# A change to a kernel

A Trainium2 kernel in Tile. Each change is traced through the code before it is run; then its result is given, and at the end why.

## The inputs

From the reference program:

~~~python
D_MODEL = 1024
BATCH = 1
SEQ = 2048
DEPTH = 1
D_MIX = D_MODEL
D_SSM = D_MIX // 2
D_CONV = D_MIX - D_SSM
SSM_GROUP = 16
N_SSM_GROUPS = D_SSM // SSM_GROUP
SSM_STATE = 64
CONV_HEAD_DIM = 64
N_CONV_HEADS = D_CONV // CONV_HEAD_DIM
CONV_WIDTH = 3
D_IN_PROJ = D_SSM + 3 * D_CONV
D_FF = 4 * D_MODEL
RMS_EPS = 1e-6
DT_MIN = 1e-3
DT_MAX = 1e-1
kernel_name = "hymba_s5_shortconv_sandwich_block"
_first_inputs = setup_inputs
_narrow_inputs = setup_inputs
~~~

The reference program's inputs, by name, type and shape:

~~~text
x: float32 [1, 2048, 1024]
g_pre_mix: float32 [1, 1024]
w_in: float32 [1, 1024, 2048]
lam_re: float32 [1, 32, 64]
lam_im: float32 [1, 32, 64]
log_dt: float32 [1, 32]
b_re: float32 [1, 32, 64, 16]
b_im: float32 [1, 32, 64, 16]
c_re: float32 [1, 32, 16, 64]
c_im: float32 [1, 32, 16, 64]
d_skip: float32 [1, 32, 16]
w_glu: float32 [1, 512, 512]
conv_w: float32 [1, 3, 512]
g_ssm_out: float32 [1, 512]
g_conv_out: float32 [1, 512]
w_out: float32 [1, 1024, 1024]
g_post_mix: float32 [1, 1024]
g_pre_mlp: float32 [1, 1024]
w_up: float32 [1, 1024, 4096]
w_down: float32 [1, 4096, 1024]
g_post_mlp: float32 [1, 1024]
~~~

## The kernel

This version passes the check below.

~~~python
import math
from contextlib import ExitStack
import concourse.bass as bass
import concourse.tile as tile
from concourse import mybir
from concourse._compat import with_exitstack
from concourse.masks import make_identity
F32 = mybir.dt.float32
F32R = mybir.dt.float32r
BF16 = mybir.dt.bfloat16
I32 = mybir.dt.int32
AF = mybir.ActivationFunctionType
ALU = mybir.AluOpType
PSUM = bass.MemoryType.PSUM
DRAM = bass.MemoryType.DRAM
P = 128
D = 1024
L = 2048
DM = 512
NG = 32
NS = 64
GH = 16
DFF = 4096
EPS = 1e-6
TC = 8
NCH = L // TC
BLK = 512
HALF = 1024
CB = BLK // TC
MAGIC = 1.5 * 2.0**23
MAGIC14 = 1.5 * 2.0 ** (23 - 14)
LN2_HI = 0.693359375
LN2_LO = 0.693147180559945309417 - LN2_HI
EXP_C = [1.0 / math.factorial(k) for k in range(1, 8)]
SIN_C = [(-1.0) ** k / math.factorial(2 * k + 1) for k in range(1, 7)]
COS_C = [(-1.0) ** k / math.factorial(2 * k) for k in range(1, 8)]
INV2PI = 0.15915494309189533577
INV_C1 = round(INV2PI * 2**14) / 2.0**14
INV_C2 = round((INV2PI - INV_C1) * 2**26) / 2.0**26
INV_C3 = INV2PI - INV_C1 - INV_C2
TWO_PI_BELOW = 6.283185
GELU_A = 1.0 / 0.044715
GELU_S = 2.0 * math.sqrt(2.0 / math.pi) * 0.044715
@with_exitstack
def block_kernel(
    ctx: ExitStack,
    tc: tile.TileContext,
    x: bass.AP,
    xt: bass.AP,
    w_u: bass.AP,
    w_cv: bass.AP,
    w_glu: bass.AP,
    w_out: bass.AP,
    w_up: bass.AP,
    w_down: bass.AP,
    lam_re: bass.AP,
    lam_im: bass.AP,
    log_dt: bass.AP,
    b_re: bass.AP,
    b_im: bass.AP,
    c_re: bass.AP,
    c_im: bass.AP,
    d_skip: bass.AP,
    g_pre_mix: bass.AP,
    g_ssm: bass.AP,
    g_conv: bass.AP,
    conv_w: bass.AP,
    g_post_mix: bass.AP,
    g_pre_mlp: bass.AP,
    g_post_mlp: bass.AP,
    out: bass.AP,
):
    nc = tc.nc
    V, A, G, T = nc.vector, nc.scalar, nc.gpsimd, nc.tensor
    def mm3(ps, lhs, rhs, start, stop):
        (lh, ll), (rh, rl) = lhs, rhs
        T.matmul(ps, lh, rh, start=start, stop=False)
        T.matmul(ps, lh, rl, start=False, stop=False)
        T.matmul(ps, ll, rh, start=False, stop=stop)
    ctx.enter_context(tc.manual_schedule(engines={mybir.EngineType.PE, mybir.EngineType.Pool}))
    const = ctx.enter_context(tc.tile_pool(name="const", bufs=1))
    dram = ctx.enter_context(tc.tile_pool(name="dram", bufs=1, space=DRAM))
    ident = const.tile([P, P], F32, name="ident")
    make_identity(nc, ident)
    ones = const.tile([P, P], F32, name="ones")
    G.memset(ones, 1.0)
    nhalf = const.tile([P, 8], F32, name="nhalf")
    G.memset(nhalf, -0.5)
    gpm = const.tile([P, 8], F32, name="gpm")
    nc.sync.dma_start(out=gpm, in_=g_pre_mix)
    rho = const.tile([P, 16], F32, name="rho")
    s2 = const.tile([P, 16], F32, name="s2")
    ztail = const.tile([P, 4, 2], F32, name="ztail")
    G.memset(ztail, 0.0)
    u_d = [dram.tile([8, P, NCH], F32, name=f"u_d{q}") for q in range(4)]
    y_d = [dram.tile([8, P, NCH], F32, name=f"y_d{q}") for q in range(4)]
    yc_d = [dram.tile([P, L], F32, name=f"yc_d{i}") for i in range(4)]
    x1_d = [dram.tile([P, D], F32, name=f"x1_d{t}") for t in range(16)]
    def rstd(dst, src, n, inv, tmp):
        G.tensor_scalar(tmp[:, :n], src, inv, EPS, op0=ALU.mult, op1=ALU.add)
        G.tensor_tensor(dst, tmp[:, :n], nhalf[:, :n], op=ALU.pow)
    pa = ExitStack()
    pl = ExitStack()
    prm = pl.enter_context(tc.tile_pool(name="prm", bufs=1, reuse_waits="tile"))
    ssm = pl.enter_context(tc.tile_pool(name="ssm", bufs=1, reuse_waits="tile"))
    act = pa.enter_context(tc.tile_pool(name="act", bufs=1, side="right", reuse_waits="tile"))
    psA = pa.enter_context(tc.tile_pool(name="psA", bufs=1, space=PSUM))
    def ps_tile(tag, shape=(P, BLK)):
        return psA.tile(list(shape), F32, name=tag, bufs={"mm": 4, "S": 1, "Y": 1, "pr": 2}[tag])
    def wrk():
        return act.tile([P, BLK], F32, name="wrk", bufs=6)
    def raw_tile():
        return act.tile([P, BLK], F32, name="raw", bufs=6)
    xt_v = xt.rearrange("(k p) t -> p k t", p=P)
    xb = {}
    rb = act.tile([P, 4, BLK], F32, name="rb", bufs=1)
    sqa = {}
    def load_x_k(blk, k, sums):
        raw = raw_tile()
        nc.sync.dma_start(out=raw, in_=xt_v[:, k, blk * BLK:(blk + 1) * BLK])
        h = act.tile([P, BLK], F32R, name="xh", bufs=16)
        l = act.tile([P, BLK], F32R, name="xl", bufs=16)
        A.activation(h, raw, AF.Copy, scale=gpm[:, k:k + 1])
        V.scalar_tensor_tensor(l, raw, gpm[:, k:k + 1], h.bitcast(F32), op0=ALU.mult, op1=ALU.subtract)
        xb.setdefault(blk, {})[k] = (h, l)
        if sums:
            sum_x_k(blk, k, raw)
        return raw
    def sum_x_k(blk, k, raw):
        if k == 0:
            sqa[blk] = wrk()
            A.activation(sqa[blk], raw, AF.Square)
        else:
            s = wrk()
            A.activation(s, raw, AF.Square)
            V.tensor_tensor(sqa[blk], sqa[blk], s, op=ALU.add)
    def split(dst_h, dst_l, raw, eng):
        A.activation(dst_h, raw, AF.Copy)
        eng.tensor_tensor(dst_l, raw, dst_h.bitcast(F32), op=ALU.subtract)
    def load_w(src, eng):
        raw = raw_tile()
        nc.sync.dma_start(out=raw, in_=src)
        h = act.tile([P, DM], F32R, name="wh", bufs=8)
        l = act.tile([P, DM], F32R, name="wl", bufs=8)
        split(h, l, raw, eng)
        return h, l
    def load_cv(ct):
        a, b = (load_w(w_cv[ct][:, j, :], V) for j in range(2))
        return [(w[0][:, P * k:P * k + P], w[1][:, P * k:P * k + P]) for w in (a, b) for k in range(4)]
    def proj(ps, w, blk):
        for k in range(8):
            mm3(ps, w[k], xb[blk][k], k == 0, k == 7)
    pss = {}
    def rho_ss(blk):
        p = ps_tile("pr", (P, 4))
        for t in range(4):
            T.matmul(p[:, t:t + 1], sqa[blk][:, t * P:(t + 1) * P], ones[:, 0:1], start=True, stop=True)
        tmp = act.tile([P, 4], F32, name="rtmp", bufs=2)
        V.tensor_scalar(tmp, p, 1.0 / D, EPS, op0=ALU.mult, op1=ALU.add)
        G.tensor_tensor(rho[:, 4 * blk:4 * blk + 4], tmp, nhalf[:, :4], op=ALU.pow)
    def rho_bc(blk):
        p = ps_tile("pr")
        for t in range(4):
            dg = act.tile([P, P], F32, name="dg", bufs=2)
            G.tensor_scalar(dg, ident, rho[:, 4 * blk + t:4 * blk + t + 1], 1.0, op0=ALU.mult, op1=ALU.mult)
            T.matmul(p[:, t * P:(t + 1) * P], ones, dg, start=True, stop=True)
        A.activation(rb[:, blk, :], p, AF.Copy)
    def u_out(q, blk, ps):
        ut = wrk().rearrange("p (s c) -> p s c", s=8)
        V.tensor_tensor(ut, ps.rearrange("p (c s) -> p s c", s=8),
                        rb[:, blk, :].rearrange("p (c s) -> p s c", s=8), op=ALU.mult)
        nc.sync.dma_start(out=u_d[q][:, :, blk * CB:(blk + 1) * CB].rearrange("s p c -> p s c"), in_=ut)
    def t16(name, n=16):
        return prm.tile([P, n], F32, name=name)
    _tmp = [0]
    def tmp16():
        _tmp[0] += 1
        return prm.tile([P, 16], F32, name="ptmp", bufs=10)
    def vexp(dst, src, scale=1.0):
        xs = tmp16()
        V.tensor_scalar(xs, src, scale, 88.7, op0=ALU.mult, op1=ALU.min)
        V.tensor_scalar(xs, xs, -88.0, None, op0=ALU.max)
        k = tmp16()
        V.tensor_scalar(k, xs, 1.0 / math.log(2.0), MAGIC, op0=ALU.mult, op1=ALU.add)
        V.tensor_scalar(k, k, MAGIC, 127.0, op0=ALU.subtract, op1=ALU.min)
        r = tmp16()
        V.scalar_tensor_tensor(r, k, -LN2_HI, xs, op0=ALU.mult, op1=ALU.add)
        V.scalar_tensor_tensor(r, k, -LN2_LO, r, op0=ALU.mult, op1=ALU.add)
        q = tmp16()
        V.tensor_scalar(q, r, EXP_C[6], None, op0=ALU.mult)
        for i in range(5, -1, -1):
            V.scalar_tensor_tensor(q, q, EXP_C[i], r, op0=ALU.add, op1=ALU.mult)
        ki = prm.tile([P, 16], I32, name="ki", bufs=2)
        V.tensor_scalar(ki, k, 127.0, float(2**23), op0=ALU.add, op1=ALU.mult)
        V.scalar_tensor_tensor(dst, q, 1.0, ki.bitcast(F32), op0=ALU.add, op1=ALU.mult)
    pm = {}
    def ssm_params():
        ld = lambda ap, n: cl(ap, n)
        def cl(ap, name, shape=(P, 16)):
            t = prm.tile(list(shape), F32, name=name)
            nc.sync.dma_start(out=t, in_=ap)
            return t
        lr = cl(lam_re, "lr")
        li = cl(lam_im, "li")
        ldt = cl(log_dt, "ldt")
        Br = cl(b_re, "br", (P, 16, GH))
        Bi = cl(b_im, "bi", (P, 16, GH))
        Cr = cl(c_re, "cr", (P, 16, GH))
        Ci = cl(c_im, "ci", (P, 16, GH))
        dsk = cl(d_skip, "dsk", (GH, NG))
        dt = t16("dt")
        vexp(dt, ldt)
        lrdt = t16("lrdt")
        V.tensor_tensor(lrdt, lr, dt, op=ALU.mult)
        w = t16("w")
        V.tensor_tensor(w, li, dt, op=ALU.mult)
        mag = t16("mag")
        vexp(mag, lrdt)
        r8 = t16("r8")
        vexp(r8, lrdt, 8.0)
        wh = t16("whi")
        V.tensor_scalar(wh.bitcast(I32), w.bitcast(I32), -4096, None, op0=ALU.bitwise_and)
        wl = t16("wlo")
        V.tensor_tensor(wl, w, wh, op=ALU.subtract)
        t1 = t16("t1")
        V.tensor_scalar(t1, wh, INV_C1, None, op0=ALU.mult)
        n1 = tmp16()
        V.tensor_scalar(n1, t1, MAGIC, MAGIC, op0=ALU.add, op1=ALU.subtract)
        f1 = t16("f1")
        V.tensor_tensor(f1, t1, n1, op=ALU.subtract)
        e = t16("e")
        V.tensor_scalar(e, w, INV_C3, None, op0=ALU.mult)
        V.scalar_tensor_tensor(e, wl, INV_C2, e, op0=ALU.mult, op1=ALU.add)
        V.scalar_tensor_tensor(e, wh, INV_C2, e, op0=ALU.mult, op1=ALU.add)
        V.scalar_tensor_tensor(e, wl, INV_C1, e, op0=ALU.mult, op1=ALU.add)
        al = t16("al")
        n2 = tmp16()
        V.tensor_tensor(al, f1, e, op=ALU.add)
        V.tensor_scalar(n2, al, MAGIC, MAGIC, op0=ALU.add, op1=ALU.subtract)
        V.tensor_tensor(f1, f1, n2, op=ALU.subtract)
        V.tensor_tensor(al, f1, e, op=ALU.add)
        h = t16("h")
        V.tensor_scalar(h, al, math.pi, None, op0=ALU.mult)
        z = t16("z")
        V.tensor_tensor(z, h, h, op=ALU.mult)
        sp = tmp16()
        V.tensor_scalar(sp, z, SIN_C[5], None, op0=ALU.mult)
        for i in range(4, -1, -1):
            V.scalar_tensor_tensor(sp, sp, SIN_C[i], z, op0=ALU.add, op1=ALU.mult)
        sh = t16("sh")
        V.scalar_tensor_tensor(sh, sp, 1.0, h, op0=ALU.add, op1=ALU.mult)
        cp = tmp16()
        V.tensor_scalar(cp, z, COS_C[6], None, op0=ALU.mult)
        for i in range(5, -1, -1):
            V.scalar_tensor_tensor(cp, cp, COS_C[i], z, op0=ALU.add, op1=ALU.mult)
        sn = t16("sn")
        V.scalar_tensor_tensor(sn, cp, 1.0, sh, op0=ALU.add, op1=ALU.mult)
        V.tensor_scalar(sn, sn, 2.0, None, op0=ALU.mult)
        cs = t16("cs")
        V.tensor_tensor(cs, sh, sh, op=ALU.mult)
        V.tensor_scalar(cs, cs, -2.0, 1.0, op0=ALU.mult, op1=ALU.add)
        pr = prm.tile([P, 16, 9], F32, name="powr")
        pi = prm.tile([P, 16, 9], F32, name="powi")
        V.memset(pr[:, :, 0:1], 1.0)
        V.memset(pi[:, :, 0:1], 0.0)
        V.tensor_tensor(pr[:, :, 1], mag, cs, op=ALU.mult)
        V.tensor_tensor(pi[:, :, 1], mag, sn, op=ALU.mult)
        for m in (1, 2, 4):
            n = m
            ar = pr[:, :, m:m + 1].to_broadcast([P, 16, n])
            ai = pi[:, :, m:m + 1].to_broadcast([P, 16, n])
            src_r, src_i = pr[:, :, 1:1 + n], pi[:, :, 1:1 + n]
            ta = prm.tile([P, 16, 4], F32, name="ta")
            tb = prm.tile([P, 16, 4], F32, name="tb")
            V.tensor_tensor(ta[:, :, :n], src_r, ar, op=ALU.mult)
            V.tensor_tensor(tb[:, :, :n], src_i, ai, op=ALU.mult)
            V.tensor_tensor(pr[:, :, 1 + m:1 + m + n], ta[:, :, :n], tb[:, :, :n], op=ALU.subtract)
            ta = prm.tile([P, 16, 4], F32, name="ta")
            tb = prm.tile([P, 16, 4], F32, name="tb")
            V.tensor_tensor(ta[:, :, :n], src_r, ai, op=ALU.mult)
            V.tensor_tensor(tb[:, :, :n], src_i, ar, op=ALU.mult)
            V.tensor_tensor(pi[:, :, 1 + m:1 + m + n], ta[:, :, :n], tb[:, :, :n], op=ALU.add)
        den = t16("den")
        d2 = tmp16()
        V.tensor_tensor(den, lr, lr, op=ALU.mult)
        V.tensor_tensor(d2, li, li, op=ALU.mult)
        V.tensor_tensor(den, den, d2, op=ALU.add)
        V.reciprocal(den, den)
        nr = t16("nr")
        V.tensor_scalar(nr, pr[:, :, 1], 1.0, None, op0=ALU.subtract)
        ni = pi[:, :, 1]
        cr_ = t16("coefr")
        ci_ = t16("coefi")
        ta_ = tmp16()
        tb_ = tmp16()
        V.tensor_tensor(ta_, nr, lr, op=ALU.mult)
        V.tensor_tensor(tb_, ni, li, op=ALU.mult)
        V.tensor_tensor(ta_, ta_, tb_, op=ALU.add)
        V.tensor_tensor(cr_, ta_, den, op=ALU.mult)
        tc_ = tmp16()
        td_ = tmp16()
        V.tensor_tensor(tc_, ni, lr, op=ALU.mult)
        V.tensor_tensor(td_, nr, li, op=ALU.mult)
        V.tensor_tensor(tc_, tc_, td_, op=ALU.subtract)
        V.tensor_tensor(ci_, tc_, den, op=ALU.mult)
        Bbr = prm.tile([P, 16, GH], F32, name="bbr")
        Bbi = prm.tile([P, 16, GH], F32, name="bbi")
        crb = cr_.unsqueeze(2).to_broadcast([P, 16, GH])
        cib = ci_.unsqueeze(2).to_broadcast([P, 16, GH])
        tA = ssm.tile([P, 16, GH], F32, name="tA", tag="big", bufs=7)
        tB = ssm.tile([P, 16, GH], F32, name="tB", tag="big", bufs=7)
        G.tensor_tensor(tA, Br, crb, op=ALU.mult)
        G.tensor_tensor(tB, Bi, cib, op=ALU.mult)
        G.tensor_tensor(Bbr, tA, tB, op=ALU.subtract)
        G.tensor_tensor(tA, Bi, crb, op=ALU.mult)
        G.tensor_tensor(tB, Br, cib, op=ALU.mult)
        G.tensor_tensor(Bbi, tA, tB, op=ALU.add)
        yield
        wr = prm.tile([P, 16, 8], F32, name="pwr")
        wi = prm.tile([P, 16, 8], F32, name="pwi")
        for s in range(8):
            G.tensor_copy(wr[:, :, s], pr[:, :, 7 - s])
            G.tensor_copy(wi[:, :, s], pi[:, :, 7 - s])
        pn = prm.tile([P, 16, 9], F32, name="pown")
        G.tensor_scalar(pn, pr, -1.0, 0.0, op0=ALU.mult, op1=ALU.add)
        fpad = []
        for i in range(4):
            fpad.append([prm.tile([P, 2, 9, GH], F32, name=f"F{i}{r}") for r in range(2)])
            for t in fpad[-1]:
                G.memset(t, 0.0)
        q1 = t16("q1")
        q2 = t16("q2")
        f8 = tmp16()
        n8 = tmp16()
        V.tensor_scalar(f8, f1, 8.0, None, op0=ALU.mult)
        V.tensor_scalar(n8, f8, MAGIC, MAGIC, op0=ALU.add, op1=ALU.subtract)
        V.tensor_tensor(f8, f8, n8, op=ALU.subtract)
        V.tensor_scalar(q1, f8, MAGIC14, MAGIC14, op0=ALU.add, op1=ALU.subtract)
        V.tensor_tensor(q2, f8, q1, op=ALU.subtract)
        V.scalar_tensor_tensor(q2, e, 8.0, q2, op0=ALU.mult, op1=ALU.add)
        io = prm.tile([P, 32], F32, name="iota")
        G.iota(io[:, 0:16], pattern=[[1, 16]], base=0, channel_multiplier=0,
               allow_small_or_imprecise_dtypes=True)
        G.iota(io[:, 16:32], pattern=[[16, 16]], base=0, channel_multiplier=0,
               allow_small_or_imprecise_dtypes=True)
        iob = io.unsqueeze(1).to_broadcast([P, 16, 32])
        ang = ssm.tile([P, 16, 32], F32, name="ang", tag="big", bufs=7)
        ang2 = ssm.tile([P, 16, 32], F32, name="ang2", tag="big", bufs=7)
        ang3 = ssm.tile([P, 16, 32], F32, name="ang3", tag="big", bufs=7)
        V.tensor_tensor(ang, iob, q1.unsqueeze(2).to_broadcast([P, 16, 32]), op=ALU.mult)
        V.tensor_tensor(ang2, iob, q2.unsqueeze(2).to_broadcast([P, 16, 32]), op=ALU.mult)
        V.tensor_tensor(ang3, ang, ang2, op=ALU.add)
        V.tensor_scalar(ang3, ang3, MAGIC, MAGIC, op0=ALU.add, op1=ALU.subtract)
        V.tensor_tensor(ang, ang, ang3, op=ALU.subtract)
        V.tensor_tensor(ang, ang, ang2, op=ALU.add)
        V.tensor_scalar(ang, ang, 0.5, -0.5, op0=ALU.min, op1=ALU.max)
        rs_ = prm.tile([P, 16, 32], F32, name="rots")
        rc_ = prm.tile([P, 16, 32], F32, name="rotc")
        A.activation(rs_, ang, AF.Sin, scale=TWO_PI_BELOW)
        A.activation(ang2, ang, AF.Abs)
        hpi = prm.tile([P, 1], F32, name="hpi")
        G.memset(hpi, math.pi / 2)
        A.activation(rc_, ang2, AF.Sin, scale=-TWO_PI_BELOW, bias=hpi)
        toep = []
        for i in range(2):
            t = prm.tile([P, 4, P], F32, name=f"toep{i}")
            G.memset(t, 0.0)
            toep.append(t)
        pm.update(r8=r8, Bbr=Bbr, Bbi=Bbi, Cr=Cr, Ci=Ci, dsk=dsk, wr=wr, wi=wi, pr=pr, pi=pi,
                  pn=pn, F=fpad, rs=rs_, rc=rc_, toep=toep)
    def cmul(eng, dst, ar, ai, br, bi, shape, tag, an=None, parts=((0, P),)):
        def tmp():
            return ssm.tile(list(shape), F32, name=tag, bufs=2)
        a, b = tmp(), tmp()
        eng.tensor_tensor(a, ar, br, op=ALU.mult)
        eng.tensor_tensor(b, ai, bi, op=ALU.mult)
        for i, (p0, p1) in enumerate(parts):
            eng.tensor_tensor(dst(0, i), a[p0:p1], b[p0:p1], op=ALU.subtract)
        a, b = tmp(), tmp()
        eng.tensor_tensor(a, ar if an is None else an, bi, op=ALU.mult)
        eng.tensor_tensor(b, ai, br, op=ALU.mult)
        for i, (p0, p1) in enumerate(parts):
            eng.tensor_tensor(dst(1, i), a[p0:p1], b[p0:p1], op=ALU.add if an is None else ALU.subtract)
    Wt, Ft, Ut, Tp, Xs, rot = {}, {}, {}, {}, {}, {}
    Gt = {}
    def prep_v(j):
        sh = [P, 8, GH]
        g = [ssm.tile(sh, F32, name=f"G{i}", bufs=2) for i in range(2)]
        cmul(G, lambda r, i: g[r],
             pm["wr"][:, j, :].unsqueeze(2).to_broadcast(sh),
             pm["wi"][:, j, :].unsqueeze(2).to_broadcast(sh),
             pm["Bbr"][:, j, :].unsqueeze(1).to_broadcast(sh),
             pm["Bbi"][:, j, :].unsqueeze(1).to_broadcast(sh), sh, "gtmp")
        Gt[j] = g
        sh = [P, 9, GH]
        f = pm["F"][j % 4]
        bc = lambda t: t[:, j, :].unsqueeze(2).to_broadcast(sh)
        cmul(G, lambda r, a: f[r][64 * a:64 * a + 64, a, :, :], bc(pm["pr"]), bc(pm["pi"]),
             pm["Cr"][:, j, :].unsqueeze(1).to_broadcast(sh),
             pm["Ci"][:, j, :].unsqueeze(1).to_broadcast(sh), sh, "ftmp", an=bc(pm["pn"]),
             parts=((0, 64), (64, P)))
        Ft[j] = f
    def prep_pe(p):
        for j in (2 * p, 2 * p + 1):
            pt = ps_tile("pr", (P, 2, P))
            for r in range(2):
                T.transpose(pt[:, r, :], Gt[j][r].rearrange("p s h -> p (s h)"), ident)
            W = ssm.tile([P, 2, P], F32, name="W", bufs=4)
            A.activation(W, pt, AF.Copy)
            Wt[j] = W
        pk = ps_tile("pr", (P, 4, P))
        for g in range(4):
            j, a = 2 * p + g // 2, g % 2
            for r, b in enumerate(("Bbr", "Bbi")):
                T.matmul(pk[:GH, g, :], pm[b][:, j, :], Ft[j][r][:, a, 0:8, :].rearrange("p k h -> p (k h)"),
                         start=r == 0, stop=r == 1)
        Ksb = ssm.tile([GH, 4, P], F32, name="Ksb", bufs=1)
        A.activation(Ksb, pk[:GH], AF.Copy)
        for g in range(4):
            V.scalar_tensor_tensor(Ksb[:, g, 0:GH], ident[:GH, :GH], pm["dsk"][:, 4 * p + g:4 * p + g + 1],
                                   Ksb[:, g, 0:GH], op0=ALU.mult, op1=ALU.add)
        toep = pm["toep"][p % 2]
        for s in range(8):
            nc.sync.dma_start(out=toep[16 * s:16 * s + 16, :, 16 * s:], in_=Ksb[:, :, 0:P - 16 * s])
        Tp[p] = toep
    def load_u(p):
        U = ssm.tile([P, 4, NCH], F32, name="U", bufs=2)
        q, g0 = p // 2, 4 * (p % 2)
        uv = u_d[q].rearrange("s (g h) c -> g s h c", h=GH)
        for g in range(4):
            nc.sync.dma_start(out=U[:, g, :], in_=uv[g0 + g])
        Ut[p] = U
    def rotation(j):
        sh = [P, 16, 16]
        t = [ssm.tile(sh, F32, name=f"rot{i}", bufs=2) for i in range(2)]
        lo = lambda n: pm[n][:, j, 0:16].unsqueeze(1).to_broadcast(sh)
        hi = lambda n: pm[n][:, j, 16:32].unsqueeze(2).to_broadcast(sh)
        cmul(G, lambda r, i: t[r], hi("rc"), hi("rs"), lo("rc"), lo("rs"), sh, "rtmp_")
        rot[j] = t
    def big():
        return ssm.tile([P, 2, NCH], F32, name="big", bufs=7)
    def ssm_s(j):
        U, W = Ut[j // 2], Wt[j]
        S = ps_tile("S", (P, 2, NCH))
        for r in range(2):
            for a in range(2):
                T.matmul(S[64 * a:64 * a + 64, r, :], W[:, r, 64 * a:64 * a + 64],
                         U[:, 2 * (j % 2) + a, :], start=True, stop=True)
        cs, sn = (t.rearrange("p a b -> p (a b)").unsqueeze(1).to_broadcast([P, 2, NCH]) for t in rot[j])
        tC, tS = big(), big()
        V.tensor_tensor(tC, S, cs, op=ALU.mult)
        V.tensor_tensor(tS, S, sn, op=ALU.mult)
        zi = big()
        V.tensor_tensor(zi[:, 0, :], tC[:, 0, :], tS[:, 1, :], op=ALU.add)
        V.tensor_tensor(zi[:, 1, :], tC[:, 1, :], tS[:, 0, :], op=ALU.subtract)
        zs = big()
        for r in range(2):
            V.tensor_tensor_scan(zs[:, r, :], pm["r8"][:, j:j + 1].to_broadcast([P, NCH]),
                                 zi[:, r, :], 0.0, op0=ALU.mult, op1=ALU.add)
        tC, tS = big(), big()
        V.tensor_tensor(tC, zs, cs, op=ALU.mult)
        V.tensor_tensor(tS, zs, sn, op=ALU.mult)
        X = big()
        V.tensor_tensor(X[:, 0, :], tC[:, 0, :], tS[:, 1, :], op=ALU.subtract)
        V.tensor_tensor(X[:, 1, :], tS[:, 0, :], tC[:, 1, :], op=ALU.add)
        Xs[j] = X
    def ssm_y(j):
        U, toep, X = Ut[j // 2], Tp[j // 2], Xs[j]
        Y = ps_tile("Y", (P, 2, NCH))
        for a in range(2):
            g = 2 * (j % 2) + a
            T.matmul(Y[:, a, :], toep[:, g, :], U[:, g, :], start=True, stop=False)
            for r in range(2):
                T.matmul(Y[:, a, 1:], Ft[j][r][:, a, 1:9, :].rearrange("p k h -> p (k h)"),
                         X[:, r, 0:NCH - 1], start=False, stop=r == 1)
        s = big()
        A.activation(s, Y, AF.Square)
        V.scalar_tensor_tensor(s, s, GELU_A, Y, op0=ALU.add, op1=ALU.mult)
        A.activation(s, s, AF.Sigmoid, scale=GELU_S)
        V.tensor_tensor(s, Y, s, op=ALU.mult)
        q, g0 = j // 4, 2 * (j % 4)
        yv = y_d[q].rearrange("s (g h) c -> g s h c", h=GH)
        for a in range(2):
            nc.sync.dma_start(out=yv[g0 + a], in_=s[:, a, :])
    wu = []
    for k in range(8):
        raw = load_x_k(2, k, False)
        wu.append(load_w(w_u[k * P:(k + 1) * P, :], V if k % 2 else G))
        sum_x_k(2, k, raw)
    def u_block(blk, kmajor, tags, hooks=()):
        pss = [ps_tile(t) for t in tags]
        wq = lambda k, q: tuple(w[:, q * P:(q + 1) * P] for w in wu[k])
        if kmajor:
            for k in range(8):
                for q in range(4):
                    mm3(pss[q], wq(k, q), xb[blk][k], k == 0, k == 7)
            for q in range(4):
                u_out(q, blk, pss[q])
        else:
            for q in range(4):
                for k in range(8):
                    mm3(pss[q], wq(k, q), xb[blk][k], k == 0, k == 7)
                if q < len(hooks):
                    hooks[q]()
                u_out(q, blk, pss[q])
    mm4 = ["mm"] * 4
    for k in range(8):
        load_x_k(3, k, True)
    ps2 = [ps_tile("mm") for _ in range(4)]
    for k in range(8):
        for q in range(4):
            mm3(ps2[q], tuple(w[:, q * P:(q + 1) * P] for w in wu[k]), xb[2][k], k == 0, k == 7)
    rho_ss(2)
    ps3 = [ps_tile("S"), ps_tile("Y"), ps_tile("mm"), ps_tile("mm")]
    def u3(q):
        for k in range(8):
            mm3(ps3[q], tuple(w[:, q * P:(q + 1) * P] for w in wu[k]), xb[3][k], k == 0, k == 7)
    u3(0)
    rho_bc(2)
    rho_ss(3)
    for q in range(4):
        u_out(q, 2, ps2[q])
    for k in range(8):
        load_x_k(0, k, True)
    u3(1)
    rho_bc(3)
    u_out(0, 3, ps3[0])
    u_out(1, 3, ps3[1])
    for q in range(2, 4):
        u3(q)
        u_out(q, 3, ps3[q])
    params = ssm_params()
    next(params)
    cw = const.tile([P, 3, 4], F32, name="cw")
    nc.sync.dma_start(out=cw, in_=conv_w)
    for k in range(8):
        load_x_k(1, k, True)
    rho_ss(0)
    def hook_b0():
        rho_bc(0)
        rho_ss(1)
    u_block(0, False, mm4, [hook_b0, lambda: rho_bc(1)])
    next(params, None)
    prep_v(0)
    prep_v(1)
    cvw = {}
    chunk = {}
    def load_chunk(n):
        i = n % 4
        for g, t in enumerate((i, 8 + i, 4 + i)):
            cvw[n, g] = load_cv(t)
    u_block(1, True, mm4)
    load_chunk(0)
    prep_pe(0)
    load_u(0)
    rotation(0)
    prep_v(2)
    prep_v(3)
    rotation(1)
    pb = ExitStack()
    sb = {}
    def open_left():
        sb["L"] = pb.enter_context(tc.tile_pool(name="sbl", bufs=1, reuse_waits="tile"))
    def open_right():
        sb["R"] = pb.enter_context(tc.tile_pool(name="sbr", bufs=1, side="right", reuse_waits="tile"))
    def c8():
        return sb["L"].tile([P, 4, 512], F32R, name="c8", bufs=4)
    def b8(dt=F32R):
        return sb["R"].tile([P, 4, 512], dt, name="b8", bufs=14)
    def h2(dt=F32R):
        return sb["L"].tile([P, 512], dt, name="h2", bufs=8)
    def s2k():
        return sb["L"].tile([P, 512], F32, name="s2k", bufs=10)
    def r4():
        return sb["R"].tile([P, D], F32, name="r4", bufs=4)
    def small(name, n, bufs=2):
        return sb["R"].tile([P, n], F32, name=name, bufs=bufs)
    def split2(h, l, src, eng):
        raw = s2k()
        nc.sync.dma_start(out=raw, in_=src)
        split(h, l, raw, eng)
    yr, yhl, mh, mc, sqs = {}, {}, {}, {}, {}
    def yprep(blk):
        if blk % 2 == 1:
            a, b = c8(), c8()
            hl = [(a[:, q, :], b[:, q, :]) for q in range(4)]
        else:
            hl = [(h2(), h2()) for q in range(4)]
        if blk % 2:
            rs = [t[:, 512 * j:512 * j + 512] for t in (r4(), r4()) for j in range(2)]
        else:
            rs = [s2k() for _ in range(4)]
        for q in range(4):
            r = rs[q].rearrange("p (s c) -> p s c", s=8)
            nc.sync.dma_start(out=r, in_=y_d[q][:, :, blk * CB:(blk + 1) * CB].rearrange("s p c -> p s c"))
            nat = lambda t: t.rearrange("p (c s) -> p s c", s=8)
            h, l = hl[q]
            A.activation(nat(h), r, AF.Copy)
            V.tensor_tensor(nat(l), r, nat(h.bitcast(F32)), op=ALU.subtract)
            yr[blk, q] = r
        yhl[blk] = hl
    events = {}
    for j in range(16):
        g = 1 + round(2.6 * j)
        events.setdefault(g, []).append(("S", j))
        events.setdefault(g + 3, []).insert(0, ("Y", j))
        if j % 2 == 0 and j:
            events.setdefault(max(0, g - 4), []).append(("P", j // 2))
    def hook(g):
        for kind, j in events.get(g, ()):
            if kind == "P":
                prep_pe(j)
                load_u(j)
            elif kind == "S":
                ssm_s(j)
                if j + 2 < 16:
                    rotation(j + 2)
                    if j % 2 == 0 and j + 4 < 16:
                        pass
            else:
                ssm_y(j)
                if j + 4 < 16:
                    prep_v(j + 4)
    g = 0
    for n in range(8):
        hf, i = divmod(n, 4)
        for b in range(2):
            blk = 2 * hf + b
            if g == 45:
                pl.close()
                open_left()
                yprep(0)
                gluh, glul = c8(), c8()
                for k in range(4):
                    split2(gluh[:, k, :], glul[:, k, :], w_glu[k * P:(k + 1) * P, :], V)
            r2 = act.tile([P, BLK], F32, name="r2", bufs=2)
            A.activation(r2, rb[:, blk, :], AF.Square)
            ps = ps_tile("mm")
            proj(ps, cvw[n, 0], blk)
            hp = wrk()
            V.tensor_tensor(hp, ps, r2, op=ALU.mult)
            hook(g)
            ps = ps_tile("mm")
            proj(ps, cvw[n, 1], blk)
            zz = act.tile([P, BLK + 2], F32, name="zz", bufs=2)
            G.tensor_copy(zz[:, 0:2], ztail[:, i, :])
            V.tensor_tensor(zz[:, 2:], ps, hp, op=ALU.mult)
            G.tensor_copy(ztail[:, i, :], zz[:, BLK:BLK + 2])
            c = wrk()
            A.activation(c, zz[:, 2:], AF.Copy, scale=cw[:, 2, i:i + 1])
            V.scalar_tensor_tensor(c, zz[:, 1:BLK + 1], cw[:, 1, i:i + 1], c, op0=ALU.mult, op1=ALU.add)
            V.scalar_tensor_tensor(c, zz[:, 0:BLK], cw[:, 0, i:i + 1], c, op0=ALU.mult, op1=ALU.add)
            hook(g + 1)
            ps = ps_tile("mm")
            proj(ps, cvw[n, 2], blk)
            yt = wrk()
            V.tensor_tensor(yt, ps, c, op=ALU.mult)
            nc.sync.dma_start(out=yc_d[i][:, blk * BLK:(blk + 1) * BLK], in_=yt)
            hook(g + 2)
            g += 3
            if b == 0 and n + 1 < 8:
                load_chunk(n + 1)
            if n == 3:
                for k in range(8):
                    load_x_k(2 + b, k, False)
    pa.close()
    open_right()
    psB = pb.enter_context(tc.tile_pool(name="psB", bufs=1, space=PSUM))
    def pst(tag, shape=(P, BLK)):
        return psB.tile(list(shape), F32, name=tag, bufs={"A": 4, "B": 2, "C": 2}[tag])
    gss = small("gss", 4, 1)
    gcv = small("gcv", 4, 1)
    gml = small("gml", 8, 1)
    nc.sync.dma_start(out=gss, in_=g_ssm)
    nc.sync.dma_start(out=gcv, in_=g_conv)
    nc.sync.dma_start(out=gml, in_=g_pre_mlp)
    def sumsq(blk, br, i, src, eng):
        if i == 0:
            sqs[blk, br] = s2k()
            A.activation(sqs[blk, br], src, AF.Square)
        else:
            t = s2k()
            A.activation(t, src, AF.Square)
            eng.tensor_tensor(sqs[blk, br], sqs[blk, br], t, op=ALU.add)
    def cprep(blk):
        h, l = b8(), b8()
        mc[blk] = (h, l)
        for i in range(4):
            yc = s2k()
            nc.sync.dma_start(out=yc, in_=yc_d[i][:, blk * BLK:(blk + 1) * BLK])
            A.activation(h[:, i, :], yc, AF.Copy, scale=gcv[:, i:i + 1])
            V.scalar_tensor_tensor(l[:, i, :], yc, gcv[:, i:i + 1], h[:, i, :].bitcast(F32),
                                   op0=ALU.mult, op1=ALU.subtract)
            sumsq(blk, 1, i, yc, V)
    def glu(blk):
        h, l = b8(), b8()
        mh[blk] = (h, l)
        for m in range(4):
            ps = pst("B")
            for k in range(4):
                mm3(ps, (gluh[:, k, m * P:(m + 1) * P], glul[:, k, m * P:(m + 1) * P]),
                    yhl[blk][k], k == 0, k == 3)
            sg = s2k()
            A.activation(sg, ps, AF.Sigmoid)
            V.tensor_tensor(sg.rearrange("p (c s) -> p c s", s=8),
                            yr[blk, m].rearrange("p s c -> p c s"),
                            sg.rearrange("p (c s) -> p c s", s=8), op=ALU.mult)
            A.activation(h[:, m, :], sg, AF.Copy, scale=gss[:, m:m + 1])
            V.scalar_tensor_tensor(l[:, m, :], sg, gss[:, m:m + 1], h[:, m, :].bitcast(F32),
                                   op0=ALU.mult, op1=ALU.subtract)
            sumsq(blk, 0, m, sg, G)
            for _ in range(2):
                next(wo_steps, None)
    wo = []
    def load_wo():
        for h in range(2):
            for k in range(4 * h, 4 * h + 4):
                wo.append(b8())
            for dh in range(2):
                for k in range(4 * h, 4 * h + 4):
                    t = wo[k]
                    split2(t[:, 2 * dh, :], t[:, 2 * dh + 1, :],
                           w_out[k * P:(k + 1) * P, dh * 512:dh * 512 + 512], V)
                    yield
    rrs = {}
    def norms(blk):
        pq = pst("C", (P, 8))
        for br in range(2):
            for t in range(4):
                c = 4 * br + t
                T.matmul(pq[:, c:c + 1], sqs[blk, br][:, t * P:(t + 1) * P], ones[:, 0:1], start=True, stop=True)
        rr = small("rr", 8)
        tmp = small("rt", 8)
        sr = small("sr", 8)
        V.tensor_copy(sr, pq)
        rh = rho[:, 4 * blk:4 * blk + 4]
        for _ in range(2):
            V.tensor_tensor(sr[:, 4:8], sr[:, 4:8], rh, op=ALU.mult)
        rstd(rr, sr, 8, 1.0 / DM, tmp)
        V.tensor_tensor(rr[:, 4:8], rr[:, 4:8], rh, op=ALU.mult)
        rrs[blk] = rr
    def junk():
        return sb["R"].tile([P, D], BF16, name="junk", bufs=1)
    def wout(blk):
        for t in range(4):
            tt = 4 * blk + t
            xx = r4()
            nc.sync.dma_start(out=xx, in_=x[tt * P:(tt + 1) * P, :])
            o = r4()
            for br, m in ((0, mh[blk]), (1, mc[blk])):
                for dh in range(2):
                    sl = slice(dh * 512, dh * 512 + 512)
                    ps = pst("A")
                    for k in range(4):
                        w = wo[4 * br + k]
                        mm3(ps, tuple(z[:, k, t * P:(t + 1) * P] for z in m),
                            (w[:, 2 * dh, :], w[:, 2 * dh + 1, :]), k == 0, k == 3)
                    if t == 0 and br == 0 and dh == 0:
                        norms(blk)
                    rr = rrs[blk]
                    if br == 0:
                        A.activation(o[:, sl], ps, AF.Copy, scale=rr[:, t:t + 1])
                    else:
                        if blk == 3 and t < 2 or t == 2 and not dh:
                            step(2)
                        V.scalar_tensor_tensor(o[:, sl], ps, rr[:, 4 + t:5 + t], o[:, sl],
                                               op0=ALU.mult, op1=ALU.add)
            s1 = small("s1", 4)
            A.activation(junk(), o, AF.Square, accum_out=s1[:, 0:1])
            rstd(s1[:, 1:2], s1[:, 0:1], 1, 1.0 / D, s1[:, 2:3])
            V.scalar_tensor_tensor(o, o, s1[:, 1:2], gpo, op0=ALU.mult, op1=ALU.mult)
            G.tensor_tensor(xx, xx, o, op=ALU.add)
            nc.sync.dma_start(out=x1_d[tt], in_=xx)
            s3 = small("s3", 4)
            A.activation(junk(), xx, AF.Square, accum_out=s3[:, 0:1])
            V.tensor_scalar(s3[:, 1:2], s3[:, 0:1], 1.0 / D, EPS, op0=ALU.mult, op1=ALU.add)
            V.reciprocal(s2[:, tt:tt + 1], s3[:, 1:2])
    hx = {}
    pending = []
    def step(n=1):
        for _ in range(n):
            if not pending:
                return
            head = pending[0]
            if not head["xs"]:
                load_h(head)
            k = head["k"]
            trans_h(head, k)
            if k == 0 and len(pending) > 1 and not pending[1]["xs"]:
                load_h(pending[1])
            head["k"] += 1
            if head["k"] == 4:
                pending.pop(0)
    def prep_h(blk, kh):
        return dict(blk=blk, kh=kh, k=0, xs=[])
    def load_h(d):
        for t in range(4):
            xx = s2k()
            nc.sync.dma_start(out=xx, in_=x1_d[4 * d["blk"] + t][:, d["kh"] * 512:d["kh"] * 512 + 512])
            d["xs"].append(xx)
    def trans_h(d, k):
        blk, kh, xs = d["blk"], d["kh"], d["xs"]
        if k == 0:
            d["hl"] = (c8(), c8()) if blk % 2 == 0 else (b8(), b8())
        hh, hl = d["hl"]
        pt = pst("C")
        for t in range(4):
            T.transpose(pt[:, t * P:(t + 1) * P], xs[t][:, k * P:(k + 1) * P], ident)
        gk = gml[:, 4 * kh + k:4 * kh + k + 1]
        A.activation(hh[:, k, :], pt, AF.Copy, scale=gk)
        V.scalar_tensor_tensor(hl[:, k, :], pt, gk, hh[:, k, :].bitcast(F32), op0=ALU.mult, op1=ALU.subtract)
        hx[blk, 4 * kh + k] = (hh[:, k, :], hl[:, k, :])
    cprep(0)
    yprep(1)
    gpo = sb["R"].tile([P, D], F32, name="gp", bufs=1)
    nc.sync.dma_start(out=gpo, in_=g_post_mix.partition_broadcast(P))
    wo_steps = load_wo()
    glu(0)
    glu(1)
    for _ in wo_steps:
        pass
    yprep(2)
    wout(0)
    glu(2)
    cprep(1)
    yprep(3)
    wout(1)
    glu(3)
    cprep(2)
    wout(2)
    cprep(3)
    def load_wm(src, eng=G):
        t = b8()
        for j in range(2):
            split2(t[:, 2 * j, :], t[:, 2 * j + 1, :], src[:, j * 512:j * 512 + 512], eng)
        return t
    upw = {}
    def load_up(f, eng=G):
        for i in range(2):
            ct = 2 * (f % NF) + i
            upw[f, i] = load_wm(w_up[ct].rearrange("p a b -> p (a b)"), eng)
    NF = DFF // 256
    pending += [prep_h(0, 0), prep_h(0, 1), prep_h(1, 0), prep_h(1, 1)]
    load_h(pending[0])
    load_up(0, V)
    wout(3)
    gpl = sb["R"].tile([P, D], F32, name="gp", bufs=1)
    nc.sync.dma_start(out=gpl, in_=g_post_mlp.partition_broadcast(P))
    hid = {}
    def up(f, b, blk):
        for i in range(2):
            w = upw[f, i]
            ps = pst("B")
            for k in range(8):
                sl = slice((k % 4) * P, (k % 4) * P + P)
                mm3(ps, (w[:, 2 * (k // 4), sl], w[:, 2 * (k // 4) + 1, sl]), hx[blk, k], k == 0, k == 7)
            r = s2k()
            A.activation(r, ps, AF.Relu)
            s = s2k()
            V.tensor_tensor(s, ps, r, op=ALU.mult)
            h, l = h2(), h2()
            split(h, l, s, V)
            hid[b, i] = (h, l)
            yield
    def down(t, f, dn, acc):
        b, tl = divmod(t, 4)
        for dh in range(2):
            sl = slice(dh * 512, dh * 512 + 512)
            ps = pst("A")
            for i in range(2):
                h, l = hid[b, i]
                tsl = slice(tl * P, tl * P + P)
                mm3(ps, (h[:, tsl], l[:, tsl]), (dn[i][:, 2 * dh, :], dn[i][:, 2 * dh + 1, :]), i == 0, i == 1)
            step()
            if f == 0:
                A.activation(acc[t][:, sl], ps, AF.Copy)
            else:
                V.tensor_tensor(acc[t][:, sl], ps, acc[t][:, sl], op=ALU.add)
    def finish(tt, a, last):
        xx = r4()
        nc.sync.dma_start(out=xx, in_=x1_d[tt])
        s1 = small("f1", 8)
        A.activation(junk(), a, AF.Square, accum_out=s1[:, 0:1])
        sc = s2[:, tt:tt + 1]
        V.tensor_tensor(s1[:, 1:2], s1[:, 0:1], sc, op=ALU.mult)
        V.tensor_tensor(s1[:, 1:2], s1[:, 1:2], sc, op=ALU.mult)
        rstd(s1[:, 2:3], s1[:, 1:2], 1, 1.0 / D, s1[:, 3:4])
        V.tensor_tensor(s1[:, 4:5], s1[:, 2:3], sc, op=ALU.mult)
        for c in range(2) if last else (slice(0, D),):
            sl = slice(c * 512, c * 512 + 512) if last else c
            V.scalar_tensor_tensor(a[:, sl], a[:, sl], s1[:, 4:5], gpl[:, sl], op0=ALU.mult, op1=ALU.mult)
            (V if last and c else G).tensor_tensor(xx[:, sl], xx[:, sl], a[:, sl], op=ALU.add)
            nc.sync.dma_start(out=out[tt * P:(tt + 1) * P, sl], in_=xx[:, sl])
    for hf in range(2):
        acc2 = [b8(F32) for _ in range(4)]
        acc = [a.rearrange("p a b -> p (a b)")[:, D * j:D * j + D] for a in acc2 for j in range(2)]
        dn = {}
        def pre(f):
            dn[f] = [load_wm(w_down[(2 * f + i) * P:(2 * f + i + 1) * P, :]) for i in range(2)]
        def ups(f, b):
            for _ in up(hf * NF + f, b, 2 * hf + b):
                pass
        def downs(f, ts):
            for t in ts:
                down(t, f, dn[f], acc)
                if f == NF - 1:
                    finish(8 * hf + t, acc[t], hf == 1)
        for f in range(NF):
            if f == 0 and hf == 0:
                pre(f)
                ups(f, 0)
                step(4)
                downs(f, range(4))
                ups(f, 1)
                load_up(1)
                downs(f, range(4, 8))
            elif f == NF - 2 and hf == 1:
                pre(f)
                ups(f, 0)
                ups(f, 1)
                load_up(hf * NF + f + 1)
                downs(f, range(4))
                pre(f + 1)
                ups(f + 1, 0)
                downs(f, range(4, 8))
                downs(f + 1, range(3))
                ups(f + 1, 1)
                downs(f + 1, range(3, 8))
            elif f < NF - 1 or hf == 0:
                pre(f)
                ups(f, 0)
                ups(f, 1)
                if f == NF - 1:
                    pending += [prep_h(2 + b, kh) for b in range(2) for kh in range(2)]
                load_up(hf * NF + f + 1)
                downs(f, range(8))
    pb.close()
_ORDER = ["x", "xt", "w_u", "w_cv", "w_glu", "w_out", "w_up", "w_down", "lam_re", "lam_im", "log_dt", "b_re", "b_im",
          "c_re", "c_im", "d_skip", "g_pre_mix", "g_ssm", "g_conv", "conv_w", "g_post_mix", "g_pre_mlp",
          "g_post_mlp"]
def _layout(inputs):
    import numpy as np
    v = {k: np.asarray(a)[0] for k, a in inputs.items()}
    ap = lambda a: a.reshape(16, 2, NS, *a.shape[2:]).transpose(1, 2, 0, *range(3, a.ndim + 1)).reshape(P, 16, *a.shape[2:])
    col = lambda a, n: a.reshape(n, P).T
    coltile = lambda w: w.reshape(8, P, -1, P).transpose(2, 1, 0, 3)
    o = {
        "x": v["x"],
        "xt": v["x"].T,
        "w_u": v["w_in"][:, :DM],
        "w_cv": coltile(v["w_in"][:, DM:]).reshape(12, P, 2, DM),
        "w_glu": v["w_glu"],
        "w_out": v["w_out"],
        "w_up": coltile(v["w_up"]).reshape(32, P, 2, DM),
        "w_down": v["w_down"],
        "lam_re": ap(v["lam_re"]),
        "lam_im": ap(v["lam_im"]),
        "log_dt": ap(np.broadcast_to(v["log_dt"][:, None], (NG, NS))),
        "b_re": ap(v["b_re"]),
        "b_im": ap(v["b_im"]),
        "c_re": ap(v["c_re"].transpose(0, 2, 1)),
        "c_im": ap(v["c_im"].transpose(0, 2, 1)),
        "d_skip": v["d_skip"].T,
        "g_pre_mix": col(v["g_pre_mix"], 8),
        "g_ssm": col(v["g_ssm_out"], 4),
        "g_conv": col(v["g_conv_out"], 4),
        "conv_w": v["conv_w"].reshape(3, 4, P).transpose(2, 0, 1),
        "g_post_mix": v["g_post_mix"],
        "g_pre_mlp": col(v["g_pre_mlp"], 8),
        "g_post_mlp": v["g_post_mlp"],
    }
    return {k: np.ascontiguousarray(a) for k, a in o.items()}
def kernel(**inputs):
    import concourse.bacc as _bacc
    from concourse.bass_utils import run_bass_kernel_spmd as _run
    nc = _bacc.Bacc("TRN2", target_bir_lowering=False, num_devices=1)
    laid = _layout(inputs)
    arrays, args = {}, []
    for name in _ORDER:
        a = laid[name]
        arrays[f"in_{name}_dram"] = a
        args.append(nc.dram_tensor(f"in_{name}_dram", a.shape, mybir.dt.from_np(a.dtype), kind="ExternalInput").ap())
    args.append(nc.dram_tensor("out_dram", (L, D), F32, kind="ExternalOutput").ap())
    with tile.TileContext(nc) as tc:
        block_kernel(tc, *args)
    r = _run(nc, [arrays], core_ids=[0])
    return r.results[0]["out_dram"].reshape(1, L, D)
~~~

## The check

Each version is built for the chip and then run in the instruction-level simulator with its race detector on. The run must end, and the outputs must be finite and agree with the reference within bounds. A version can fail by a data race, a semaphore race, a deadlock, NaN or inf, wrong values, a read of memory that it has not written, or a refusal by the build. The simulator fills memory that was never written with NaN and refuses most reads of bytes that still belong to an earlier tile. Tile gives a tile its slot at its first write; tiles of one tag take their slots in the order in which the code first writes them, while other ready work may be reordered; a deadlock over slots is found when the kernel is built.

## Change 1, to the kernel above

~~~diff
--- before.py
+++ after.py
@@ -401,13 +401,13 @@
              parts=((0, 64), (64, P)))
         Ft[j] = f
     def prep_pe(p):
-        for j in (2 * p, 2 * p + 1):
-            pt = ps_tile("pr", (P, 2, P))
-            for r in range(2):
-                T.transpose(pt[:, r, :], Gt[j][r].rearrange("p s h -> p (s h)"), ident)
-            W = ssm.tile([P, 2, P], F32, name="W", bufs=4)
-            A.activation(W, pt, AF.Copy)
-            Wt[j] = W
+        pt = ps_tile("pr", (P, 4, P))
+        W = ssm.tile([P, 4, P], F32, name="W", bufs=2)
+        for i in range(4):
+            T.transpose(pt[:, i, :], Gt[2 * p + i // 2][i % 2].rearrange("p s h -> p (s h)"), ident)
+        A.activation(W, pt, AF.Copy)
+        for i in range(2):
+            Wt[2 * p + i] = W[:, 2 * i:2 * i + 2, :]
         pk = ps_tile("pr", (P, 4, P))
         for g in range(4):
             j, a = 2 * p + g // 2, g % 2
@@ -667,21 +667,23 @@
     open_right()
     psB = pb.enter_context(tc.tile_pool(name="psB", bufs=1, space=PSUM))
     def pst(tag, shape=(P, BLK)):
-        return psB.tile(list(shape), F32, name=tag, bufs={"A": 4, "B": 2, "C": 2}[tag])
+        return psB.tile(list(shape), F32, name=tag, bufs={"A": 4, "B": 3, "C": 1}[tag])
     gss = small("gss", 4, 1)
     gcv = small("gcv", 4, 1)
     gml = small("gml", 8, 1)
     nc.sync.dma_start(out=gss, in_=g_ssm)
     nc.sync.dma_start(out=gcv, in_=g_conv)
     nc.sync.dma_start(out=gml, in_=g_pre_mlp)
-    def sumsq(blk, br, i, src, eng):
+    def sumsq(blk, br, i, src):
+        t = s2k()
+        if br:
+            A.activation(t, src, AF.Square)
+        else:
+            G.tensor_tensor(t, src, src, op=ALU.mult)
         if i == 0:
-            sqs[blk, br] = s2k()
-            A.activation(sqs[blk, br], src, AF.Square)
+            sqs[blk, br] = t
         else:
-            t = s2k()
-            A.activation(t, src, AF.Square)
-            eng.tensor_tensor(sqs[blk, br], sqs[blk, br], t, op=ALU.add)
+            (V if br else G).tensor_tensor(sqs[blk, br], sqs[blk, br], t, op=ALU.add)
     def cprep(blk):
         h, l = b8(), b8()
         mc[blk] = (h, l)
@@ -691,7 +693,7 @@
             A.activation(h[:, i, :], yc, AF.Copy, scale=gcv[:, i:i + 1])
             V.scalar_tensor_tensor(l[:, i, :], yc, gcv[:, i:i + 1], h[:, i, :].bitcast(F32),
                                    op0=ALU.mult, op1=ALU.subtract)
-            sumsq(blk, 1, i, yc, V)
+            sumsq(blk, 1, i, yc)
     def glu(blk):
         h, l = b8(), b8()
         mh[blk] = (h, l)
@@ -708,7 +710,7 @@
             A.activation(h[:, m, :], sg, AF.Copy, scale=gss[:, m:m + 1])
             V.scalar_tensor_tensor(l[:, m, :], sg, gss[:, m:m + 1], h[:, m, :].bitcast(F32),
                                    op0=ALU.mult, op1=ALU.subtract)
-            sumsq(blk, 0, m, sg, G)
+            sumsq(blk, 0, m, sg)
             for _ in range(2):
                 next(wo_steps, None)
     wo = []
@@ -723,22 +725,23 @@
                            w_out[k * P:(k + 1) * P, dh * 512:dh * 512 + 512], V)
                     yield
     rrs = {}
-    def norms(blk):
-        pq = pst("C", (P, 8))
-        for br in range(2):
-            for t in range(4):
-                c = 4 * br + t
-                T.matmul(pq[:, c:c + 1], sqs[blk, br][:, t * P:(t + 1) * P], ones[:, 0:1], start=True, stop=True)
-        rr = small("rr", 8)
-        tmp = small("rt", 8)
-        sr = small("sr", 8)
-        V.tensor_copy(sr, pq)
+    def norms(blk, br):
+        pq = pst("C", (P, 4))
+        for t in range(4):
+            T.matmul(pq[:, t:t + 1], sqs[blk, br][:, t * P:(t + 1) * P], ones[:, 0:1], start=True, stop=True)
+        rr = small(f"rr{br}", 4)
+        sr = small("sr", 4)
         rh = rho[:, 4 * blk:4 * blk + 4]
-        for _ in range(2):
-            V.tensor_tensor(sr[:, 4:8], sr[:, 4:8], rh, op=ALU.mult)
-        rstd(rr, sr, 8, 1.0 / DM, tmp)
-        V.tensor_tensor(rr[:, 4:8], rr[:, 4:8], rh, op=ALU.mult)
-        rrs[blk] = rr
+        if br:
+            V.tensor_tensor(sr, pq, rh, op=ALU.mult)
+            V.tensor_tensor(sr, sr, rh, op=ALU.mult)
+            V.tensor_scalar(sr, sr, 1.0 / DM, EPS, op0=ALU.mult, op1=ALU.add)
+        else:
+            V.tensor_scalar(sr, pq, 1.0 / DM, EPS, op0=ALU.mult, op1=ALU.add)
+        G.tensor_tensor(rr, sr, nhalf[:, :4], op=ALU.pow)
+        if br:
+            V.tensor_tensor(rr, rr, rh, op=ALU.mult)
+        rrs[blk, br] = rr
     def junk():
         return sb["R"].tile([P, D], BF16, name="junk", bufs=1)
     def wout(blk):
@@ -755,15 +758,15 @@
                         w = wo[4 * br + k]
                         mm3(ps, tuple(z[:, k, t * P:(t + 1) * P] for z in m),
                             (w[:, 2 * dh, :], w[:, 2 * dh + 1, :]), k == 0, k == 3)
-                    if t == 0 and br == 0 and dh == 0:
-                        norms(blk)
-                    rr = rrs[blk]
+                    if t == 0 and dh == 0:
+                        norms(blk, br)
+                    rr = rrs[blk, br]
                     if br == 0:
                         A.activation(o[:, sl], ps, AF.Copy, scale=rr[:, t:t + 1])
                     else:
-                        if blk == 3 and t < 2 or t == 2 and not dh:
+                        if blk == 3 and t < 2:
                             step(2)
-                        V.scalar_tensor_tensor(o[:, sl], ps, rr[:, 4 + t:5 + t], o[:, sl],
+                        V.scalar_tensor_tensor(o[:, sl], ps, rr[:, t:t + 1], o[:, sl],
                                                op0=ALU.mult, op1=ALU.add)
             s1 = small("s1", 4)
             A.activation(junk(), o, AF.Square, accum_out=s1[:, 0:1])
~~~

### Trace

1. The hunks, in order.
 - `prep_pe`: one "pr" tile (P,4,P) takes four transposes, one copy fills a W tile [P,4,P] with `bufs=2`, and `Wt` holds slices of it.
 - `pst`: PSUM tags become A 4, B 3, C 1.
 - `sumsq`: the square for `br` 0 moves from ScalarE to GpSimd, and `eng` becomes a choice on `br`; both callers lose the argument.
 - `norms(blk, br)`: one branch per call, pq (P,4), tags "rr0", "rr1", "sr" of 4 columns; "rt" goes.
 - `wout`: norms is called for each branch at `t == 0 and dh == 0`, the scalar index becomes `t`, and the `t == 2 and not dh` steps go.

2. `prep_pe` shape and indices. 4·128·4 bytes = 2048, so pt is exactly one bank, and psA stays 4+1+1+2 = 8 banks. i = 0..3 gives (j,r) = (2p,0), (2p,1), (2p+1,0), (2p+1,1). `W[:, 2 * i:2 * i + 2, :]` hands columns 0,1 to 2p and 2,3 to 2p+1. `ssm_s` reads `W[:, r, 64 * a:64 * a + 64]`, the same (j,r) block. Do four transposes in one bank disturb one another? The Trainium skill's PSUM page has first_mm clear bits and not data, and nothing accumulates here. All 512 columns are written before the copy reads them.

3. W slots: 2 tiles of 2 KiB against 4 of 1 KiB, the same bytes. Can W of pair p+2 block on pair p in PE order? S of j sits at 1+round(2.6j). Pair 0 is last read by S1 at g=4; prep_pe(2) is at g4−4 = 11−4 = 7. Middle: pair 3 is last read by S7 at 19; prep_pe(5) is at 27−4 = 23. Last: pair 5 is last read by S11 at 30; prep_pe(7) is at 37−4 = 33. The last reader always comes first, so the slot frees.

4. Gt has two slots per part. prep_v(4) runs with Y0 at g=4 and needs Gt[2] released; prep_pe(1) is at 6−4 = 2. prep_v(5) runs with Y1 at 7, and Gt[3] was also read at 2. The PE order of transposes is unchanged, so Pool meets no new wait.

5. psB: 4+3+1 = 8 banks. With one C slot, each C tile needs the previous one read before PE can pass. For norms(blk,0), pq is read by one `V.tensor_scalar` into `sr`, which depends only on those matmuls. norms(blk,1) comes two A tiles later, and its pq is read by one `V.tensor_tensor`. Neither reader waits on later PE work.

6. C in `trans_h`: the readers write `hh` and `hl`, so could a reader wait for a slot that only later PE work frees? In wout(3), b8 holds wo 8, mh[3] 2, mc[3] 2 and upw 2 = 14, all full. A blk 1 transpose there would need two more b8 tiles, freed only by the rest of wout(3); with one C slot the following transpose would then stop PE. How many steps now fall inside wout(3)? t=0 gives two calls of 2, t=1 two calls of 2: 8. The heads (0,0) and (0,1) take 4 each, both blk 0, which uses c8. The gluh, glul and yprep(3) tiles on c8 finished with glu(3), so their 4 slots are free. No blk 1 transpose is inside; the removed condition is what would have made it the ninth step.

7. Are 8 steps enough? `ups(0, 0)` reads hx[0, 0..7], set by exactly those 8. Then `step(4)` does (1,0) and `downs(f, range(4))` makes 8 step calls, the first four doing (1,1) and the rest returning on empty pending. `ups(f, 1)` follows and reads hx[1, 0..7], all set. For blk 0 to 2, pending is empty during wout, so the removed condition did nothing there.

8. b8 after wout(3), in order of first write: dn[0] 2, hl(1,0) 2, hl(1,1) 2, acc tiles 4, upw for f=1 2. With upw 2 that makes 14. The 12 slots of wo, mh and mc are released by earlier PE work, so evictions for (1,0) and (1,1) proceed. At f=15 of the first half the 16 down steps put blk 2 in c8 and blk 3 in b8. hl(1,*) is last read by ups(15,1), before those downs, so C again drains.

9. s2k, 10 slots. In wout(3), step 1 loads (0,1): 4+4 = 8 live. Step 5 loads (1,0) after (0,0) is finished: 8 again. Afterwards 4 are held by (1,0), then dn raws pass through before r and s; step(4) loads (1,1). `sqs[blk, 1]` now lives until branch 1: is an s2k tile asked for in between? The br 0, dh 1 code writes none, and in wout(3) norms(3,1) precedes `step(2)`. At wout(0) the live set is sqs 0/0, 0/1, 1/0 and four yr of yprep(2): 7. This closes.

10. `sumsq` on Pool: `G.tensor_tensor(t, src, src, op=ALU.mult)` has sg and t in SBUF, fp32, no PSUM. sg is fully written by Sigmoid and the in-place product before. t is written whole, then added into sqs by Pool; Tile orders sg's release after the Pool read. Slots waited for by Pool are freed by earlier-coded work, so its manual order makes no cycle.

11. norms arithmetic. Branch 0: sum/DM + EPS, power −0.5. Branch 1: sum·rho·rho/DM + EPS, power −0.5, times rho, as before. `nhalf[:, :4]` is filled with −0.5. `V.tensor_tensor(sr, pq, rh)` has a single PSUM input, which VectorE permits; pow on Pool takes SBUF only. Four N=1 matmuls with start clear bits only, the columns being disjoint. `rrs[blk, br]` is set at t=0, dh=0 before any read of it; columns t=0..3 match the token tiles. rr0 and rr1 have two slots each and serve one blk at a time.

12. Weighing: values and coverage are unchanged, PSUM fills 8 banks both times, and no slot waits on later work. The riskiest access is the single C slot under the transposes of wout(3), closed by `if blk == 3 and t < 2:`, which stops at 8 steps, all in c8. The forecast is a pass.

Verdict before the run: it passes the check (chance of passing: 90 in 100).

### Result

The version passed the check.

## Why change 1 passed

A near version deadlocked:

~~~text
DeadlockException: Deadlock detected!
Tile gp_6522 (needed by I-6523, InstDMACopy from kernel.py::851) is waiting for a slot of tag 'gp' (without tag= or offset=, a tile's tag is its name) of pool 'sbr' (bufs=1); all of that tag's slots are held by gp_4619.
Tile s2k_6538 (needed by I-6539, InstDMACopy from kernel.py::580) is waiting for a slot of tag 's2k' (without tag= or offset=, a tile's tag is its name) of pool 'sbl' (bufs=10); all of that tag's slots are held by s2k_6297, s2k_6299, s2k_6301, s2k_6303, s2k_6407, s2k_6409, s2k_6411, s2k_6413, s2k_6529, s2k_6533.
[cut]
~~~

From that version to this one:

~~~diff
--- before.py
+++ after.py
@@ -765,5 +765,5 @@
                         A.activation(o[:, sl], ps, AF.Copy, scale=rr[:, t:t + 1])
                     else:
-                        if blk == 3 and t < 2 or t == 2 and not dh:
+                        if blk == 3 and t < 2:
                             step(2)
                         V.scalar_tensor_tensor(o[:, sl], ps, rr[:, t:t + 1], o[:, sl],
~~~

The place most easily broken is the PSUM tag "C", which change 1 cuts from two slots to one. PE is under `manual_schedule`, so it stops at a transpose whose slot is not free.

During `wout(3)` all 14 `b8` slots are held: `wo` 8, `mh[3]` 2, `mc[3]` 2, `upw` 2. Blocks with even `blk` take `c8` in `trans_h`, odd ones `b8()`. `if blk == 3 and t < 2:` allows 2·2·2 = 8 steps, exactly heads (0,0) and (0,1), all in `c8`.

The near version differs only by `or t == 2 and not dh`, which adds a ninth and tenth step for head (1,0). The ninth transpose fills the only C slot; its readers write `hh` and `hl`, which need `b8` slots that only the rest of `wout(3)` frees. The tenth needs the C slot, so PE never gets there. In the original kernel the same condition stood beside `"C": 2`, and both transposes fitted.

The message agrees: `gp_4619`, likely `gpo`, is never released because `wout(3)` cannot finish. The s2k holders are likely four tiles each of (1,0) and (1,1), plus two raws waiting behind them. The printed message does not show the C and `b8` waits. The deciding rule, slots per tag with PE in code order, comes from the code and the message.

On a chip. No chip run of this version is shown, and a pass in the simulator leaves that open.

The trace in hindsight. Step 6 decided it: it counted 14 `b8` tiles, 8 steps, and named the removed condition as what would have made the ninth step, after which "the following transpose would then stop PE". The near run confirms that a deadlock follows.

Step 8 is false in one place: "in order of first write: dn[0] 2, hl(1,0) 2, hl(1,1) 2, acc tiles 4, upw for f=1 2". `load_up(1)` stands before `downs(f, range(4, 8))`, so two accumulator tiles come first, then the two `upw` tiles, then the last two accumulator tiles. The total of 14 still holds.

The pass settles, for the build and simulator, the doubts about the W slots, s2k and the moved squares.

To carry over. When a change cuts a PSUM tag's slots under a manual PE order, count how many tiles of that tag are written before their readers' own destination slots can free, and check which conditional calls add one more.
